# A change to a kernel

A Trainium2 kernel in Tile. Each change is traced through the code before it is run; then its result is given, and at the end why.

## The reference

~~~python
import math
import jax, jax.numpy as jnp
from jax import lax
import numpy as np
D_MODEL = 1024
BATCH = 1
SEQ = 2048
DEPTH = 1
HEAD_DIM = 128
HEADS_PER_GROUP = 4
DILATED_GROUPS = ((128, 1), (512, 4), (2048, 16))
N_GROUPS = 3
N_ATTN_HEADS = N_GROUPS * HEADS_PER_GROUP
QKV_WIDTH = N_ATTN_HEADS * HEAD_DIM
ATTN_WIDTH = HEADS_PER_GROUP * HEAD_DIM
CONV_WIDTH = D_MODEL
CONV_K = 3
N_BUCKETS = 32
MAX_EXACT = 16
MAX_DISTANCE = 2048
BLOCK = 128
DEEPNORM_ALPHA = (2.0 * DEPTH) ** 0.25
DEEPNORM_BETA = (8.0 * DEPTH) ** -0.25
LN_EPS = 1e-5
NEG_INF = -1e30
COL_WIDTHS = (QKV_WIDTH, QKV_WIDTH, QKV_WIDTH, ATTN_WIDTH,
              CONV_WIDTH, CONV_WIDTH, CONV_WIDTH, CONV_WIDTH,
              D_MODEL, D_MODEL)
IN_COLS = 4 * QKV_WIDTH // 4 * 3 // 3 * 1 * 3 + ATTN_WIDTH + 4 * CONV_WIDTH + 2 * D_MODEL
kernel_name = "hybrid_dilated_attn_shortconv_gated_merge"
def _split_cols(proj):
    offsets = []
    acc = 0
    for w in COL_WIDTHS[:-1]:
        acc += w
        offsets.append(acc)
    return jnp.split(proj, offsets, axis=-1)
def _t5_bucket(dist):
    n = jnp.maximum(dist, 1).astype(jnp.float32)
    large = MAX_EXACT + (jnp.log(n / MAX_EXACT) / math.log(MAX_DISTANCE / MAX_EXACT)
                         * (N_BUCKETS - MAX_EXACT)).astype(jnp.int32)
    large = jnp.minimum(large, N_BUCKETS - 1)
    return jnp.where(dist < MAX_EXACT, dist, large)
def _dilated_group_attention(q, k, v, bias_tab, window, dilation):
    bsz, seq, n_h, e = q.shape
    sub_len = seq // dilation
    n_blk = -(-sub_len // BLOCK)
    sub_pad = n_blk * BLOCK
    n_steps = window // dilation
    def to_sub(t):
        t = t.reshape(bsz, sub_len, dilation, n_h, e).transpose(0, 2, 3, 1, 4)
        return jnp.pad(t, ((0, 0), (0, 0), (0, 0), (0, sub_pad - sub_len), (0, 0)))
    def band(t):
        t = jnp.pad(t, ((0, 0), (0, 0), (0, 0), (BLOCK, 0), (0, 0)))
        t = t.reshape(bsz, dilation, n_h, n_blk + 1, BLOCK, e)
        return jnp.concatenate([t[:, :, :, :-1], t[:, :, :, 1:]], axis=4)
    qb = to_sub(q).reshape(bsz, dilation, n_h, n_blk, BLOCK, e)
    kb = band(to_sub(k))
    vb = band(to_sub(v))
    a_idx = jnp.arange(BLOCK)[:, None]
    b_idx = jnp.arange(2 * BLOCK)[None, :]
    steps = a_idx + BLOCK - b_idx
    key_sub = jnp.arange(n_blk)[:, None, None] * BLOCK - BLOCK + b_idx[None]
    valid = ((steps >= 0) & (steps <= n_steps))[None] & (key_sub >= 0)
    bucket = _t5_bucket(jnp.maximum(steps, 0) * dilation)
    bias = bias_tab[bucket].transpose(2, 0, 1).astype(jnp.float32)
    s = jnp.einsum('bdhnqe,bdhnke->bdhnqk', qb, kb).astype(jnp.float32) * (HEAD_DIM ** -0.5)
    s = s + bias[None, None, :, None]
    s = jnp.where(valid[None, None, None], s, NEG_INF)
    lse = jax.nn.logsumexp(s, axis=-1)
    p = jnp.exp(s - lse[..., None]).astype(v.dtype)
    o = jnp.einsum('bdhnqk,bdhnke->bdhnqe', p, vb)
    o = o.reshape(bsz, dilation, n_h, sub_pad, e)[:, :, :, :sub_len]
    lse = lse.reshape(bsz, dilation, n_h, sub_pad)[..., :sub_len]
    o = o.transpose(0, 3, 1, 2, 4).reshape(bsz, seq, n_h, e)
    lse = lse.transpose(0, 3, 1, 2).reshape(bsz, seq, n_h)
    return o, lse
def _layer_norm(x, g, b):
    xf = x.astype(jnp.float32)
    mu = jnp.mean(xf, axis=-1, keepdims=True)
    var = jnp.mean(jnp.square(xf - mu), axis=-1, keepdims=True)
    return ((xf - mu) * lax.rsqrt(var + LN_EPS) * g + b).astype(x.dtype)
def setup_inputs(seed: int = 0) -> dict:
    key = jax.random.key(seed)
    ks = jax.random.split(key, 14)
    f32 = jnp.float32
    x = jax.random.normal(ks[0], (BATCH, SEQ, D_MODEL), f32)
    c = jax.random.normal(ks[1], (BATCH, D_MODEL), f32)
    w_ada = jax.random.normal(ks[2], (DEPTH, D_MODEL, 3 * D_MODEL), f32) * (0.1 * D_MODEL ** -0.5)
    b_ada = jax.random.normal(ks[3], (DEPTH, 3 * D_MODEL), f32) * 0.01
    n_cols = sum(COL_WIDTHS)
    col_scale = np.ones((n_cols,), np.float32)
    col_scale[2 * QKV_WIDTH:3 * QKV_WIDTH] = DEEPNORM_BETA
    w_in = jax.random.normal(ks[4], (DEPTH, D_MODEL, n_cols), f32) * (D_MODEL ** -0.5) * jnp.asarray(col_scale)
    conv_w = jax.random.normal(ks[5], (DEPTH, CONV_K, CONV_WIDTH), f32) * (CONV_K ** -0.5)
    conv_b = jax.random.normal(ks[6], (DEPTH, CONV_WIDTH), f32) * 0.01
    rel_bias = jax.random.normal(ks[7], (N_BUCKETS, N_ATTN_HEADS), f32) * 0.5
    w_attn_out = jax.random.normal(ks[8], (DEPTH, ATTN_WIDTH, D_MODEL), f32) * (ATTN_WIDTH ** -0.5) * DEEPNORM_BETA
    w_conv_out = jax.random.normal(ks[9], (DEPTH, CONV_WIDTH, D_MODEL), f32) * (CONV_WIDTH ** -0.5) * DEEPNORM_BETA
    w_o = jax.random.normal(ks[10], (DEPTH, D_MODEL, D_MODEL), f32) * (D_MODEL ** -0.5) * DEEPNORM_BETA
    ln_g = 1.0 + jax.random.normal(ks[11], (DEPTH, D_MODEL), f32) * 0.01
    ln_b = jax.random.normal(ks[12], (DEPTH, D_MODEL), f32) * 0.01
    return {"x": x, "c": c, "w_ada": w_ada, "b_ada": b_ada, "w_in": w_in,
            "conv_w": conv_w, "conv_b": conv_b, "rel_bias": rel_bias,
            "w_attn_out": w_attn_out, "w_conv_out": w_conv_out, "w_o": w_o,
            "ln_g": ln_g, "ln_b": ln_b}
def reference(x, c, w_ada, b_ada, w_in, conv_w, conv_b, rel_bias,
              w_attn_out, w_conv_out, w_o, ln_g, ln_b):
    bsz, seq, _ = x.shape
    for layer in range(DEPTH):
        mod = jax.nn.silu(c) @ w_ada[layer] + b_ada[layer]
        shift, scale, gate = jnp.split(mod, 3, axis=-1)
        h = x * (1.0 + scale[:, None]) + shift[:, None]
        proj = h @ w_in[layer]
        q, k, v, g_attn, u, b_gate, c_gate, g_conv, m_attn, m_conv = _split_cols(proj)
        q = q.reshape(bsz, seq, N_ATTN_HEADS, HEAD_DIM)
        k = k.reshape(bsz, seq, N_ATTN_HEADS, HEAD_DIM)
        v = v.reshape(bsz, seq, N_ATTN_HEADS, HEAD_DIM)
        outs, lses = [], []
        for gi, (window, dilation) in enumerate(DILATED_GROUPS):
            hs = slice(gi * HEADS_PER_GROUP, (gi + 1) * HEADS_PER_GROUP)
            o_g, lse_g = _dilated_group_attention(q[:, :, hs], k[:, :, hs], v[:, :, hs],
                                                  rel_bias[:, hs], window, dilation)
            outs.append(o_g)
            lses.append(lse_g)
        o_all = jnp.stack(outs, axis=0)
        wts = jax.nn.softmax(jnp.stack(lses, axis=0), axis=0)
        o = jnp.sum(wts[..., None].astype(o_all.dtype) * o_all, axis=0).reshape(bsz, seq, ATTN_WIDTH)
        a_out = (o * jax.nn.silu(g_attn)) @ w_attn_out[layer]
        z = c_gate * u
        zp = jnp.pad(z, ((0, 0), (CONV_K - 1, 0), (0, 0)))
        cw = conv_w[layer]
        y_conv = (cw[0] * zp[:, :-2] + cw[1] * zp[:, 1:-1] + cw[2] * zp[:, 2:]) + conv_b[layer]
        s_out = (b_gate * y_conv * jax.nn.silu(g_conv)) @ w_conv_out[layer]
        merged = jax.nn.sigmoid(m_attn) * a_out + jax.nn.sigmoid(m_conv) * s_out
        y = merged @ w_o[layer]
        x = _layer_norm(DEEPNORM_ALPHA * x + (1.0 + gate[:, None]) * y, ln_g[layer], ln_b[layer])
    return x
_drawn_inputs = setup_inputs
def setup_inputs(seed=0):
    import zlib
    import numpy as np
    out = dict(_drawn_inputs(seed))
    spreads = {}
    factors = {'c': 3.084,
     'w_ada': 3.014,
     'b_ada': 8.0,
     'conv_b': 27.478,
     'rel_bias': 8.0,
     'w_attn_out': 7.581,
     'ln_g': 32.143,
     'ln_b': 32.633}
    for name, (base, spread) in spreads.items():
        noise = np.random.default_rng([zlib.crc32(name.encode()), seed]).standard_normal(out[name].shape)
        drawn = base * np.exp(spread * noise) if base else spread * noise
        out[name] = __import__('jax').numpy.asarray(drawn.astype(out[name].dtype))
    for name, factor in factors.items():
        out[name] = (out[name] * factor).astype(out[name].dtype)
    return out
~~~

## The kernel

This version passes the check below. Parts that the changes do not touch are left out, as marked.

~~~python
import math
from contextlib import ExitStack, contextmanager
import numpy as np
import concourse.bass as bass
import concourse.tile as tile
from concourse import mybir
from concourse.masks import make_identity
from concourse._compat import with_exitstack
F32 = mybir.dt.float32
F32R = mybir.dt.float32r
AF = mybir.ActivationFunctionType
ALU = mybir.AluOpType
AX = mybir.AxisListType
P = 128
DM = 1024
SEQ = 2048
KT = DM // P
CH = 512
NCH = SEQ // CH
NH = 4
DILATIONS = (1, 4, 16)
N_BUCKETS = 32
MAX_EXACT = 16
MAX_DISTANCE = 2048
QSCALE = 128.0 ** -0.5
ALPHA = 2.0 ** 0.25
LN_EPS = 1e-5
MASKED = 1e30
LAG = 384
W_Q, W_K, W_G, W_U, W_B, W_C, W_GC, W_MA, W_MC = 0, 12, 24, 28, 36, 44, 52, 60, 68
def bucket_rows():
    oh = np.zeros((N_BUCKETS + 1, 3, LAG), np.float32)
    y = np.arange(LAG)
    u = 255 - y
    ok = (u >= 0) & (u <= 128)
    for g, dil in enumerate(DILATIONS):
        dist = np.maximum(u, 0) * dil
        n = np.maximum(dist, 1).astype(np.float32)
        large = MAX_EXACT + (np.log(n / np.float32(MAX_EXACT)) / np.float32(math.log(MAX_DISTANCE / MAX_EXACT))
                             * np.float32(N_BUCKETS - MAX_EXACT)).astype(np.int32)
        b = np.where(dist < MAX_EXACT, dist, np.minimum(large, N_BUCKETS - 1))
        oh[b[ok], g, y[ok]] = -1.0
# ... lines 43 to 49 stand in the diff
        return psum1.tile([P, CH], F32, tag=tag, bufs=bufs, name=tag)
    def load_raw(src):
        raw = wp.tile([P, DM], F32, name="raw", bufs=2)
        SP.dma_start(raw, src)
        return raw
    def split_unit(raw):
        hi = wp.tile([P, DM], F32R, name="whi", bufs=4)
        lo = wp.tile([P, DM], F32R, name="wlo", bufs=4)
# ... lines 58 to 65 stand in the diff
        def pre():
            for k in range(KT):
                xs = hp.tile([P, CH], F32, name="xs", bufs=3)
                SP.dma_start(xs, src[:, k, :])
                V.tensor_scalar(xs, xs, scp[:, k:k + 1], mod[:, 0, k:k + 1], op0=ALU.mult, op1=ALU.add)
                parts_of(xs, store)
        return pre
    def prep_rows(srcs, store):
        def pre():
            for src in srcs:
                xs = hp.tile([P, CH], F32, name="xs", bufs=3)
                SP.dma_start(xs, src)
                parts_of(xs, store)
        return pre
    segs = []
    later = {}
    def seg(srcs, fn, pre=None):
        segs.append([srcs, fn, pre])
    def after(i, fn):
        later.setdefault(i, []).append(fn)
    def run_segs():
        raws, units = {}, {}
        n_raw = n_unit = 0
        for i in range(len(segs)):
            while n_raw < min(i + 5, len(segs)):
                raws[n_raw] = [load_raw(s) for s in segs[n_raw][0]]
                n_raw += 1
                while n_unit < min(i + 3, n_raw):
                    if segs[n_unit][2] is not None:
                        segs[n_unit][2]()
                    units[n_unit] = [split_unit(r) for r in raws.pop(n_unit)]
                    n_unit += 1
            while n_unit < min(i + 3, len(segs)):
                if segs[n_unit][2] is not None:
                    segs[n_unit][2]()
                units[n_unit] = [split_unit(r) for r in raws.pop(n_unit)]
                n_unit += 1
            segs[i][1](i, *units.pop(i))
            for f in later.pop(i, []):
                f()
        while later:
            for f in later.pop(min(later)):
                f()
        segs.clear()
    def gemm(unit, rhs, base=0):
        ps = bank("mm", 3)
        for k, xk in enumerate(rhs):
            sl = slice((base + k) * P, (base + k + 1) * P)
            pass3(ps, [t[:, sl] for t in unit], xk, k == 0, k == len(rhs) - 1)
        return ps
    def pass3(o, a, b, start, stop):
        PE.matmul(o, a[0], b[0], start=start, stop=False)
        PE.matmul(o, a[0], b[1], start=False, stop=False)
        PE.matmul(o, a[1], b[0], start=False, stop=stop)
    def classes(t):
# ... lines 121 to 131 stand in the diff
        kr = kq.tile([P, P + CH], F32, name="kr", bufs=1)
        SP.dma_start(qr, qk_scr[g * NH + j, :, c * CH:(c + 1) * CH])
        SP.dma_start(kr[:, P - n0:], qk_scr[12 + g * NH + j, :, c * CH - n0:(c + 1) * CH])
        qh = kq.tile([P, CH], F32R, name="qh", bufs=2)
        kh = kq.tile([P, P + CH], F32R, name="kh", bufs=2)
        if g == 2:
            q, k = qh.bitcast(F32), kh[:, P:].bitcast(F32)
            S.activation(classes(q), classes_of(qr), AF.Copy, scale=-QSCALE)
            S.copy(classes(k), classes_of(kr[:, P:]))
            box["qk"] = q, k
            return
        ql = kq.tile([P, CH], F32R, name="ql", bufs=2)
        kl = kq.tile([P, P + CH], F32R, name="kl", bufs=2)
        S.activation(qh, qr, AF.Copy, scale=-QSCALE)
        V.scalar_tensor_tensor(ql, qr, -QSCALE, qh.bitcast(F32), op0=ALU.mult, op1=ALU.subtract)
        split(kh[:, P - n0:], kl[:, P - n0:], kr[:, P - n0:])
        box["qk"] = (qh, ql), (kh, kl)
    def attention(i, g, j, c, box, v, voff, vprev, st, done):
        P_t, keys, PT = [None] * 4, [None] * 4, {}
        vs = slice(voff, voff + P)
        def qk():
            q, k = box["qk"]
            for b0 in (0, 2):
                ps = bank("s", 2)
                rows = []
                for b in (b0, b0 + 1):
                    o = ps[:, (b - b0) * 256:(b - b0 + 1) * 256]
                    qs = slice(b * P, (b + 1) * P)
                    keys[b] = (b - 1, b)
                    w, src = slice(0, 256), slice(0, 256)
                    if g == 2:
                        keys[b] = (b,)
                        w, src = slice(P, 256), slice(0, P)
                        PE.matmul(o[:, src], q[:, qs], k[:, qs], start=True, stop=True)
                    else:
                        first = b == 0 and (g == 1 or c == 0)
                        ks = slice(b * P, (b + 2) * P)
                        if first:
                            keys[b] = (b,)
                            w, src = slice(P, 256), slice(0, P)
                            ks = slice(P, 3 * P)
                        pass3(o, [t[:, qs] for t in q], [t[:, ks] for t in k], True, True)
                    rows.append((b, w, o[:, src]))
                for b, w, sc in rows:
                    pt = pa.tile([P, 256], F32, name="p", bufs=8)
                    P_t[b] = pt
                    bias = nb[g][j][:, w] if g < 2 else nb[g][j]
                    col = j * 4 + b
                    V.tensor_tensor_reduce(pt[:, w], sc, bias, 1.0, 3e38, ALU.add, ALU.min,
                                           accum_out=st[:, 0, col:col + 1])
                    S.activation(pt[:, w], pt[:, w], AF.Exp, scale=-1.0, bias=st[:, 0, col:col + 1],
                                 accum_out=st[:, 1, col:col + 1])
# ... lines 184 to 189 left out
        def whole(name, ps, sl, bufs):
            t = pa.tile([P, CH], F32, name=name, bufs=bufs)
# ... lines 192 to 194 left out
        def parts(ps, n):
            hi = pa.tile([P, CH], F32R, name="pth", bufs=2)
            lo = pa.tile([P, CH], F32R, name="ptl", bufs=2)
            split(hi[:, :n], lo[:, :n], ps[:, :n])
            return hi, lo
        def tr():
            if g == 2:
                t = whole("ptf", transposed([(b, b) for b in range(4)]), slice(0, CH), 1)
# ... lines 203 to 211 left out
            t = whole("ptf", ps, slice(256, 384 + len(edge) * P), 1)
            PT[3] = t[:, :P]
            PT[-1] = t[:, P:256] if edge else None
        def pv():
# ... lines 216 to 220 left out
            else:
                for kb in (0, 2, 1):
                    pass3(ps[:, kb * P:(kb + 2) * P], [t[:, kb, vs] for t in v[:2]], PT[kb], kb == 0, False)
                if PT[-1] is not None:
# ... lines 225 to 227 left out
        after(i, qk)
        after(i + 1, tr)
        after(i + 2, pv)
    def heads_of(g, c, h, h_block, vprev, st, done):
        vts = []
        for pair in range(2):
            va = pa.tile([P, 3, 256], F32R, name="va", bufs=3)
            vb = pa.tile([P, 3, 256], F32R, name="vb", bufs=3) if g < 2 else None
            v3 = pa.tile([P, 256], F32, name=f"v3{pair}", bufs=2)
            vts.append((va, vb, v3))
            box = {}
            def vseg(i, *units, b0, box=box, va=va, vb=vb, v3=v3):
                if units:
                    box["u"] = units
                ps = bank("mm", 3)
                for b in (b0, b0 + 1):
                    o = ps[:, (b - b0) * 256:(b - b0 + 1) * 256]
                    for k in range(KT):
                        hi, lo = box["u"][k // 4]
                        sl = slice((k % 4) * 256, (k % 4 + 1) * 256)
                        pass3(o, [h_block(t, b) for t in h[k]], (hi[:, sl], lo[:, sl]), k == 0, k == KT - 1)
# ... lines 249 to 251 left out
                if g == 2:
                    S.copy(dst.bitcast(F32), src)
                else:
                    split(dst, vb[:, b0:b0 + n].rearrange("p b k -> p (b k)"), src)
                if n == 1:
                    S.copy(v3, ps[:, 256:])
            for b0 in (0, 2):
                i = len(segs)
                seg([w_v[g, pair, 0], w_v[g, pair, 1]] if b0 == 0 else [],
                    lambda i, *units, b0=b0, vseg=vseg: vseg(i, *units, b0=b0))
            for n in range(2):
                j, at = 2 * pair + n, i + 1 + n
                qk_box = {}
                after(at - 2, lambda j=j, qk_box=qk_box: load_qk(g, j, c, qk_box))
# ... lines 266 to 294 stand in the diff
        ps = bank("pt", 2)
        PE.transpose(ps[:32, :P], st.rearrange("p s c -> p (s c)"), ident)
        rows = pm.tile([32, P], F32, name="rows", bufs=2)
        V.tensor_copy(rows, ps[:32, :P])
        write(rows)
    def pre_all(first, src, h, g):
        make = prep(src, h)
        def pre():
            if g is not None:
                load_nb(g)
            make()
        segs[first][2] = pre
    for c in range(NCH):
        h = []
        first = len(segs)
        for g in (1, 2):
            st = kq.tile([P, 2, 16], F32, name="st", bufs=3)
            def done(j, ps, g=g, c=c, st=st):
                ot = pm.tile([P, CH], F32, name=f"o0{j % 2}")
# ... lines 314 to 317 left out
                SP.dma_start(o_scr[g - 1, j, :, c].rearrange("b p n -> p b n"),
                             ot.rearrange("p (b n) -> p b n", b=4))
                if j < NH - 1:
                    return
                def write(rows):
                    for s in range(2):
                        for jj in range(NH):
                            r = rows[s * 16 + jj * 4:s * 16 + jj * 4 + 4, :]
                            if g == 1:
                                SP.dma_start(st_scr[0, :, jj, :, s, c, :],
                                             r.rearrange("b (k n) -> b k n", k=4))
                            else:
                                for b in range(4):
                                    SP.dma_start(
                                        st_scr[1, b, jj, :, s, c, :].rearrange("k (r a) -> r k a", r=4),
# ... lines 333 to 342 left out
    for c in range(NCH):
        h = []
        first = len(segs)
        st = kq.tile([P, 2, 16], F32, name="st", bufs=3)
        o0, box = [None] * NH, {}
        def done(j, ps, c=c, st=st, o0=o0, box=box):
            o0[j] = pm.tile([P, CH], F32, name=f"o0{j}")
            V.tensor_copy(o0[j], ps)
            if j < NH - 1:
                return
            def write(rows):
                for s in range(2):
                    SP.dma_start(st0_scr[c, s], rows[s * 16:(s + 1) * 16, :])
            stats_out(st, write)
            al = pm.tile([NH * 4, 2, 3, P], F32, name="al")
            SP.dma_start(al[:, :, 0, :], st0_scr[c].rearrange("s j n -> j s n"))
            for g in (1, 2):
                raw = pm.tile([NH * 4, 2, P], F32, name="alr", bufs=2)
                SP.dma_start(raw, st_scr[g - 1, c].rearrange("j k s c n -> (j k) s (c n)"))
                for s in range(2):
                    if g == 1:
                        V.tensor_copy(al[:, s, g, :].rearrange("j (n c) -> j c n", c=4),
                                      raw[:, s, :].rearrange("j (c n) -> j c n", c=4))
                    else:
                        V.tensor_copy(al[:, s, g, :].rearrange("j (a r c) -> j c r a", r=4, c=4),
                                      raw[:, s, :].rearrange("j (c r a) -> j c r a", r=4, c=4))
            nm = pm.tile([NH * 4, P], F32, name="nm")
# ... lines 370 to 373 left out
            S.activation(al[:, 0], al[:, 0], AF.Exp)
# ... lines 375 to 380 left out
            SP.dma_start(al_scr[c].rearrange("g j n -> j g n"), al[:, 0])
        def merge(j, c=c, o0=o0):
            alpha = []
            for g in range(3):
                ab = pm.tile([P, CH], F32, name="ab", bufs=3)
                t = al_scr[c, g, j * 4]
                SP.dma_start(ab, bass.AP(tensor=t.tensor, offset=t.offset, ap=[[0, P], [1, CH]]))
                alpha.append(ab)
            ab = alpha[0]
            V.tensor_mul(o0[j], o0[j], ab)
            for g in (1, 2):
                og = pm.tile([P, 4, P], F32, name="og", bufs=2)
                SP.dma_start(og, o_scr[g - 1, j, c].rearrange("c p n -> p c n"))
                av = alpha[g].rearrange("p (n c) -> p c n", c=4)
                V.tensor_mul(av, av, og)
                V.tensor_add(o0[j], o0[j], alpha[g])
            gt = pm.tile([P, CH], F32, name="gt", bufs=1)
# ... lines 398 to 413 stand in the diff
def layer_kernel(ctx: ExitStack, tc: tile.TileContext, x, xm, xn, cvec, wada, bada, w_main, w_v,
                 convw, convb, relb, onehot, w_ao, w_co, w_o, ln_g, ln_b, out):
    nc = tc.nc
    V, S, G, PE, SP = nc.vector, nc.scalar, nc.gpsimd, nc.tensor, nc.sync
    PAIR = 2 * CH
    dram = ctx.enter_context(tc.tile_pool(name="dram", bufs=1, space=bass.MemoryType.DRAM))
    const = ctx.enter_context(tc.tile_pool(name="const", bufs=1))
# ... lines 421 to 424 left out
    mod = const.tile([P, 3, KT], F32, name="mod")
    badat = const.tile([P, 3, KT], F32, name="badat")
    scp = const.tile([P, KT], F32, name="scp")
    cw = const.tile([P, KT, 4], F32, name="cw")
    powe = const.tile([P, 1], F32, name="powe")
    halo = const.tile([P, KT, 2], F32, name="halo")
    gate_acc = const.tile([P, 4], F32, name="gate_acc")
    lagd = dram.tile([3, NH, LAG], F32, name="lagd")
    nb_scr = dram.tile([3, NH, P, 256], F32, name="nb_scr")
    qk_scr = dram.tile([24, P, SEQ], F32, name="qk_scr")
    ga_scr = dram.tile([NH, P, SEQ], F32, name="ga_scr")
    o_scr = dram.tile([2, NH, NCH, NCH, P, P], F32, name="o_scr")
    st_scr = dram.tile([2, NCH, NH, 4, 2, NCH, 32], F32, name="st_scr")
    st0_scr = dram.tile([NCH, 2, NH * 4, P], F32, name="st0_scr")
    al_scr = dram.tile([NCH, 3, NH * 4, P], F32, name="al_scr")
# ... lines 440 to 480 stand in the diff
        b11, b12, b21, b22 = xa[:, :CH], xa[:, CH:PAIR], xb[:, :CH], xb[:, CH:PAIR]
        t1, t2, t4 = half(), half(), half()
        t_split(T, 1, i, b11)
        t_split(T, 2, i, b21)
        V.tensor_sub(t1, b12, b11)
        V.tensor_sub(t2, b22, t1)
# ... lines 487 to 493 left out
    def s_split(w, src, tag, bufs):
        n = src.shape[1]
        hi = w.tile([P, n], F32R, name=tag + "h", bufs=bufs)
        lo = w.tile([P, n], F32R, name=tag + "l", bufs=bufs)
        split(hi, lo, src)
        return hi, lo
    def stationary_parts(w, raw1, raw2, n):
        S_ = {}
        def put(p, pair, at):
            S_[p] = tuple(t[:, at * n:(at + 1) * n] for t in pair)
# ... lines 504 to 518 left out
        s4 = half()[:, :n]
# ... lines 520 to 529 left out
    def keep(bank):
        r = half()
        S.copy(r, bank)
# ... lines 533 to 555 left out
    def products_by_row(S_, T, rows, c11, c12, c21, c22):
# ... lines 557 to 562 left out
        r2, r3 = half(), half()
# ... lines 564 to 570 left out
    def flush(n=0):
        while len(todo) > n:
            todo.pop(0)()
    def load_parts(w, src1, src2, n):
        raws = []
        for src in ((src1, src2) if src2 is not None else (src1,)):
            raw = raw_tile()
            SP.dma_start(raw, src)
            raws.append(raw)
        if src2 is None:
            raws = [raws[0][:, :2 * n], raws[0][:, 2 * n:]]
        return stationary_parts(w, raws[0], raws[1], n)
    def step(w, src1, src2, n, uses, pre=None, how=None):
        S_ = load_parts(w, src1, src2, n)
        flush()
        if pre is not None:
            pre()
        for T, rows, consumer in uses:
            todo.append(lambda T=T, rows=rows, consumer=consumer: (how or products)(S_, T, rows, *consumer()))
    def sum_to(dst):
        return lambda r, bank: V.tensor_add(dst, r, bank)
    def t_rows(T, loads):
        def pre():
            for i, load in loads:
                xa, xb = big(), big()
# ... lines 596 to 598 left out
    def silu_c(cb, sg):
        SP.dma_start(cb, bcast_row(cvec, DM))
        S.activation(sg, cb, AF.Sigmoid)
        V.tensor_mul(cb, cb, sg)
    def dot_v(wt, cb, junk, acc):
        for q in range(4):
            sl = slice(q * 256, (q + 1) * 256)
            V.tensor_tensor_reduce(junk, wt[:, sl], cb[:, sl], 1.0, 0.0, ALU.mult, ALU.add,
                                   accum_out=acc[:, q:q + 1])
    def dot_g(wt, cb, acc):
        G.tensor_mul(wt, wt, cb)
        for q in range(4):
            sl = slice(q * 256, (q + 1) * 256)
            S.activation(wt[:, sl], wt[:, sl], AF.Copy, accum_out=acc[:, q:q + 1])
    def dot_end(m, k, acc):
        V.tensor_reduce(mod[:, m, k:k + 1], acc, axis=AX.X, op=ALU.add)
        V.tensor_add(mod[:, m, k:k + 1], mod[:, m, k:k + 1], badat[:, m, k:k + 1])
    def load_h(p, i):
        def load(xa, xb):
            for t, k in ((xa, i), (xb, i + 4)):
                for cc in range(2):
                    SP.dma_start(t[:, cc * CH:(cc + 1) * CH], xn[2 * p + cc, :, k, :])
                S.activation(t[:, :PAIR], t[:, :PAIR], AF.Identity, scale=scp[:, k:k + 1],
                             bias=mod[:, 0, k:k + 1])
        return load
    def bias_rows():
        rb, flip = const.tile([N_BUCKETS + 1, 3 * NH], F32, name="rb"), row()[:, :P]
        V.memset(rb, 1.0)
        SP.dma_start(rb[:N_BUCKETS], relb)
        for g in range(3):
            oh, lg = half(), half()
            SP.dma_start(oh[:N_BUCKETS + 1, :LAG], onehot[:, g])
            pl = ps_bank()
            PE.matmul(pl[:NH, :LAG], rb[:, g * NH:(g + 1) * NH], oh[:N_BUCKETS + 1, :LAG], start=True, stop=True)
            S.copy(lg[:NH, :LAG], pl[:NH, :LAG])
            SP.dma_start(lagd[g], lg[:NH, :LAG])
# ... lines 635 to 638 left out
    def bias_tiles(g, flip):
        w, hks = 256 if g < 2 else P, []
        for j0 in range(0, NH, 2):
            hk = half()
            hks.append(hk)
# ... lines 644 to 646 left out
                             bass.AP(tensor=t.tensor, offset=t.offset + 256 - w, ap=[[1, P], [1, w]]))
        def tiles():
            for j0, hk in zip(range(0, NH, 2), hks):
                r, pf = half(), ps_bank()
                for j in range(2):
                    PE.matmul(pf[:, j * 256:j * 256 + w], flip, hk[:, j * 256:j * 256 + w], start=True, stop=True)
                for j in range(2):
# ... lines 654 to 660 stand in the diff
        cb = row()
        with tc.tile_pool(name="ada", bufs=1, reuse_waits="tile") as ada:
            silu_c(cb, big()[:, :DM])
            SP.dma_start(badat, bada)
            def first_h(i):
                def load(xa, xb):
                    for t, k in ((xa, i), (xb, i + 4)):
                        ws = []
                        for m in (1, 0):
                            wt = ada.tile([P, DM], F32, name="wt", bufs=5)
                            SP.dma_start(wt, wada[m, k])
                            ws.append(wt)
# ... lines 673 to 677 left out
                            dot_g(ws[1], cb, acc[:, 1])
                        dot_end(1, k, acc[:, 0])
                        V.tensor_scalar_add(scp[:, k:k + 1], mod[:, 1, k:k + 1], 1.0)
                        dot_end(0, k, acc[:, 1])
                    load_h(0, i)(xa, xb)
                return load
            S0 = load_parts(w, w_main[W_Q + NH], w_main[W_Q + NH + 1], CH)
# ... lines 685 to 690 stand in the diff
        SP.dma_start(cw[:, :, 3], convb)
        def gate_part(k):
            if k == 0:
                cbox.append(row())
                silu_c(cbox[0], big()[:, :DM])
            wt = raw_tile()
            SP.dma_start(wt, wada[2, k])
            dot_v(wt, cbox[0], half()[:, :256], gate_acc)
# ... lines 699 to 701 left out
        for p in range(2):
# ... lines 703 to 706 left out
            order = [u + g * NH + j for g in (1, 2, 0) for u in (W_Q, W_K) for j in (0, 2)]
            for u in order:
                def heads(u=u, p=p):
                    local = u % (3 * NH) < NH
                    m = [big()[:, :PAIR] for _ in range(2)]
                    def put(k, at):
                        def f(r, bank):
                            if local:
                                V.tensor_add(m[k][:, at * CH:(at + 1) * CH], r, bank)
                            else:
                                V.tensor_add(m[k].rearrange("q (c n a) -> q c n a", c=4, n=2)[:, :, at],
                                             r.rearrange("q (a c) -> q c a", c=4),
                                             bank.rearrange("q (a c) -> q c a", c=4))
                            if (k, at) not in ((0, 1), (1, 0)):
                                return
                            if local:
                                SP.dma_start(qk_scr[u + k, :, p * PAIR:(p + 1) * PAIR], m[k])
                            else:
                                SP.dma_start(qk_scr[u + k].rearrange("q (c s a) -> q c s a", c=4, s=2)[:, :, p],
# ... lines 726 to 729 left out
                if p == 0 and u == W_Q + NH:
                    todo.append(lambda heads=heads, T=T: products_by_row(S0, T, range(4), *heads()))
# ... lines 732 to 734 left out
                if p == 0 and u == W_K + 2 * NH:
                    flips.append(bias_rows())
                if p == 0 and u in (W_Q, W_Q + 2, W_K):
                    todo.append(bias_tiles((W_Q, W_Q + 2, W_K).index(u), flips[0]))
            for j in range(0, NH, 2):
                def silus(j=j, p=p):
                    m = [big()[:, :PAIR] for _ in range(2)]
                    def put(k, at):
                        def f(r, bank):
                            s, o = half(), m[k][:, at:at + CH]
                            V.tensor_add(o, r, bank)
                            S.activation(s, o, AF.Sigmoid)
                            V.tensor_mul(o, o, s)
                            if (k, at) in ((0, CH), (1, 0)):
                                SP.dma_start(ga_scr[j + k, :, p * PAIR:(p + 1) * PAIR], m[k])
# ... lines 750 to 752 left out
            for n in range(KT):
                box = {}
                def conv(box=box, n=n):
                    z = box["z"] = big()
                    V.tensor_copy(z[:, 0:2], halo[:, n, :])
                    def zmul(at):
                        def f(r, bank):
                            t = half()
                            V.tensor_add(t, r, bank)
                            V.tensor_mul(z[:, 2 + at:2 + at + CH], t, z[:, 2 + at:2 + at + CH])
                        return f
                    def u1(r, bank):
                        V.tensor_add(z[:, 2 + CH:2 + PAIR], r, bank)
                        V.tensor_mul(z[:, 2 + CH:2 + PAIR], z[:, 2 + CH:2 + PAIR], box["c1"])
                        V.tensor_copy(halo[:, n, :], z[:, PAIR:PAIR + 2])
                        y = box["y"] = big()[:, :PAIR]
                        S.activation(y, z[:, 0:PAIR], AF.Identity, scale=cw[:, n, 0:1], bias=cw[:, n, 3:4])
                        V.scalar_tensor_tensor(y, z[:, 1:PAIR + 1], cw[:, n, 1:2], y, op0=ALU.mult, op1=ALU.add)
                        V.scalar_tensor_tensor(y, z[:, 2:PAIR + 2], cw[:, n, 2:3], y, op0=ALU.mult, op1=ALU.add)
                    def c1(r, bank):
                        box["c1"] = half()
                        V.tensor_add(box["c1"], r, bank)
                    return sum_to(z[:, 2:2 + CH]), u1, zmul(0), c1
                def gates(box=box, n=n, p=p):
                    g = big()[:, :PAIR]
                    y = box["y"]
                    def g1(r, bank):
                        V.tensor_add(g[:, CH:], r, bank)
                        V.tensor_mul(y, y, g)
                        S.activation(g, g, AF.Sigmoid)
                        V.tensor_mul(y, y, g)
                        V.tensor_mul(y, y, box["b"])
                        SP.dma_start(y_scr[p, n], y)
                    def bs(at):
                        def f(r, bank):
                            V.tensor_add(box["b"][:, at:at + CH], r, bank)
                        return f
                    box["b"] = big()[:, :PAIR]
# ... lines 791 to 793 left out
            for d in range(KT):
                def mixes(p=p, d=d):
                    m = [big()[:, :PAIR] for _ in range(2)]
                    def out_(k):
                        S.activation(m[k], m[k], AF.Sigmoid)
                        SP.dma_start(sg_scr[p, k, d], m[k])
# ... lines 800 to 804 left out
                        out_(1)
                    if p == 0:
                        gate_part(d)
                    return sum_to(m[0][:, :CH]), c12, c21, sum_to(m[1][:, CH:])
                step(w, w_main[W_MA + d], w_main[W_MC + d], CH, [(T, range(4), mixes)])
        flush()
    with ExitStack() as stage:
# ... lines 812 to 821 stand in the diff
            if i == 0:
                gate_row = rows_["gate"] = row()
                for hh in range(2):
                    pg = ps_bank()
# ... lines 826 to 832 stand in the diff
                V.tensor_mul(t[:, :DM], t[:, :DM], rows_["gate"])
            if i == 3:
                for name, src in (("g", ln_g), ("b", ln_b)):
                    rows_[name] = row()
                    SP.dma_start(rows_[name], bcast_row(src, DM))
        return load
    pre = t_rows(T, [(i, load_w(i)) for i in range(4)])
# ... lines 840 to 861 stand in the diff
                    V.tensor_mul(z, z, rows_["g"])
                    G.tensor_add(z, z, rows_["b"])
                    SP.dma_start(out[rows, :], z)
                return f
            return put(0, 0, False), put(0, 1, True), put(1, 0, True), put(1, 1, False)
        step(w, mg_scr[tb].rearrange("q k t -> q (k t)"), mg_scr[tb + 1].rearrange("q k t -> q (k t)"),
             CH, [(T, range(4), norm)], pre, products_by_row if tb == 0 else None)
        pre = None
    flush()
def kernel(x, c, w_ada, b_ada, w_in, conv_w, conv_b, rel_bias, w_attn_out, w_conv_out, w_o, ln_g, ln_b):
# ... lines 872 to 876 left out
    aw = NH * P
# ... lines 878 to 882 left out
    cols += [3 * qkv + aw + i * DM for i in range(7)]
    q, k, v = (win[:, cols[i]:cols[i + 1]] for i in range(3))
    g_attn = win[:, cols[3]:cols[4]]
    u, bg, cg, gc, ma, mc = (win[:, cols[i]:cols[i] + DM] for i in range(4, 10))
    w_main = np.concatenate([stationary(w) for w in (q, k, g_attn, u, bg, cg, gc, ma, mc)])
    w_v = v.reshape(2, 4, P, 3, 2, 256).transpose(3, 4, 0, 2, 1, 5).reshape(3, 2, 2, P, DM)
    ao = stationary(np.asarray(w_attn_out)[0])
    ao = ao.reshape(4, 2, P, aw).transpose(0, 2, 1, 3).reshape(4, P, 2 * aw)
    wo = np.asarray(w_o)[0].reshape(4, 2, P, 2, CH).transpose(3, 0, 2, 1, 4).reshape(2, 4, P, 2 * CH)
    ins = {
        "x": x0,
        "xm": x0.reshape(CH, NCH, KT, P).transpose(1, 3, 2, 0),
        "xn": x0.reshape(NCH, CH, KT, P).transpose(0, 3, 2, 1),
        "cvec": np.asarray(c).reshape(1, DM),
        "wada": np.asarray(w_ada)[0].T.reshape(3, KT, P, DM),
        "bada": np.asarray(b_ada)[0].reshape(3, KT, P).transpose(2, 0, 1),
        "w_main": w_main,
        "w_v": w_v,
        "convw": np.asarray(conv_w)[0].reshape(3, KT, P).transpose(1, 2, 0),
        "convb": np.asarray(conv_b)[0].reshape(KT, P).T,
        "relb": np.asarray(rel_bias),
        "onehot": bucket_rows(),
        "w_ao": ao,
        "w_co": stationary(np.asarray(w_conv_out)[0]),
        "w_o": wo,
        "ln_g": np.asarray(ln_g).reshape(1, DM),
        "ln_b": np.asarray(ln_b).reshape(1, DM),
# ... lines 910 to 912 left out
    args = [nc.dram_tensor(n, t.shape, mybir.dt.from_np(t.dtype), kind="ExternalInput").ap()
            for n, t in ins.items()]
    args.append(nc.dram_tensor("out_y", (SEQ, DM), F32, kind="ExternalOutput").ap())
# ... lines 916 to 918 left out
    return r.results[0]["out_y"].reshape(1, SEQ, DM)
~~~

## The check

Each version is built for the chip and then run in the instruction-level simulator with its race detector on. The run must end, and the outputs must be finite and agree with the reference within bounds. A version can fail by a data race, a semaphore race, a deadlock, NaN or inf, wrong values, a read of memory that it has not written, or a refusal by the build. The simulator fills memory that was never written with NaN and refuses most reads of bytes that still belong to an earlier tile. Tile gives a tile its slot at its first write; tiles of one tag take their slots in the order in which the code first writes them, while other ready work may be reordered; a deadlock over slots is found when the kernel is built. The race detector takes semaphore waits and drains, with what follows from them, as order. Queue order serves between TensorE's matmuls and transposes, except in the row-tile case below; on another engine it does not order a compute instruction's write after an earlier compute instruction's read, whatever the distance. It also counts as data races, when nothing orders them, two engines on one PSUM bank and 32-partition quadrant, reads included; two matmuls from different row tiles of one tiling mode into one bank and quadrant; and two Pool instructions in which different Q7 cores both read or both write the same 16 partitions, the cores being counted from each operand's start partition. A wait on an engine's compute instruction covers its earlier compute instructions. Most reads of SBUF or PSUM bytes last written under another tensor's name are refused, padding included.

## Change 1, to the kernel above

~~~diff
--- before.py
+++ after.py
@@ -43,7 +43,7 @@
         oh[N_BUCKETS, g, ~ok] = MASKED
     return oh
 def attention_stage(tc, psum1, wp, hp, kq, pa, pm, split, ident, scp, mod, w_v, w_ao, w_co, xm, xn,
-                    qk_scr, nb_scr, ga_scr, o_scr, st_scr, st0_scr, al_scr, om_scr, y_scr, sg_scr, pa_scr, mg_scr):
+                    qk_scr, nb_scr, ga_scr, o_scr, st_scr, st0_scr, al_scr, om_scr, y_scr, sg_scr, mg_scr):
     nc = tc.nc
     V, S, G, PE, SP = nc.vector, nc.scalar, nc.gpsimd, nc.tensor, nc.sync
     def bank(tag, bufs):
@@ -58,8 +58,8 @@
         split(hi, lo, raw)
         return hi, lo
     def parts_of(xs, store):
-        hi = hp.tile([P, CH], F32R, name="hhi", bufs=13)
-        lo = hp.tile([P, CH], F32R, name="hlo", bufs=13)
+        hi = hp.tile([P, CH], F32R, name="hhi", bufs=14)
+        lo = hp.tile([P, CH], F32R, name="hlo", bufs=14)
         split(hi, lo, xs)
         store.append((hi, lo))
     def prep(src, store):
@@ -121,11 +121,12 @@
         return t.rearrange("p (r a) -> p r a", r=4)
     def classes_of(t):
         return t.rearrange("p (a r) -> p r a", r=4)
-    nb = [[kq.tile([P, P if g == 2 else 256], F32, name=f"nb{g % 2}{j}" if g < 2 else f"nb{g}{j}")
-           for j in range(NH)] for g in range(3)]
+    nb = [None] * 3
     def load_nb(g):
+        w = P if g == 2 else 256
+        nb[g] = [kq.tile([P, w], F32, name=f"nb{max(g, 1)}{j}") for j in range(NH)]
         for j in range(NH):
-            SP.dma_start(nb[g][j], nb_scr[g, j, :, :256 if g < 2 else P])
+            SP.dma_start(nb[g][j], nb_scr[g, j, :, :w])
     def load_qk(g, j, c, box):
         n0 = P if g == 0 and c > 0 else 0
         qr = kq.tile([P, CH], F32, name="qr", bufs=1)
@@ -266,29 +267,25 @@
                 attention(at, g, j, c, qk_box, vts[pair], n * P, vprev[pair] if vprev else None, st,
                           lambda ps, j=j: done(j, ps))
         return vts
-    def co_segs(c):
-        ys, at = [], slice((c % 2) * CH, (c % 2 + 1) * CH)
+    def out_segs(c):
+        os_, ys, at, box = [], [], slice((c % 2) * CH, (c % 2 + 1) * CH), {}
         for d in range(KT):
-            def coseg(i, unit, d=d):
-                sg = pm.tile([P, CH], F32, name="sg", bufs=2)
-                SP.dma_start(sg, sg_scr[c // 2, 1, d, :, at])
+            def gate(which, d=d):
+                sg = pm.tile([P, CH], F32, name=f"sg{which}", bufs=2)
+                SP.dma_start(sg, sg_scr[c // 2, which, d, :, at])
+                return sg
+            def coseg(i, unit, d=d, gate=gate):
+                sg = box["co"] = gate(1)
                 V.tensor_mul(sg, sg, gemm(unit, ys))
-                SP.dma_start(pa_scr[c // 2, d, :, at], sg)
-            seg([w_co[d]], coseg, prep_rows([y_scr[c // 2, k, :, at] for k in range(KT)], ys) if d == 0 else None)
-    def ao_segs(c):
-        os_, at, box = [], slice((c % 2) * CH, (c % 2 + 1) * CH), {}
-        for d in range(KT):
-            def aoseg(i, *units, d=d):
+            def aoseg(i, *units, d=d, gate=gate):
                 if units:
                     box["u"] = units[0]
-                sg = pm.tile([P, CH], F32, name="sg", bufs=2)
-                co = pm.tile([P, CH], F32, name="co", bufs=2)
-                SP.dma_start(sg, sg_scr[c // 2, 0, d, :, at])
-                SP.dma_start(co, pa_scr[c // 2, d, :, at])
+                sg = gate(0)
                 V.tensor_mul(sg, sg, gemm(box["u"], os_, base=(d % 2) * NH))
-                V.tensor_add(sg, sg, co)
+                V.tensor_add(sg, sg, box["co"])
                 SP.dma_start(mg_scr[c * 4:(c + 1) * 4, :, d, :].rearrange("b q t -> q b t"),
                              sg.rearrange("q (b t) -> q b t", t=P))
+            seg([w_co[d]], coseg, prep_rows([y_scr[c // 2, k, :, at] for k in range(KT)], ys) if d == 0 else None)
             seg([w_ao[d // 2]] if d % 2 == 0 else [], aoseg,
                 prep_rows([om_scr[c, :, j, :] for j in range(NH)], os_) if d == 0 else None)
     def stats_out(st, write):
@@ -398,16 +395,17 @@
             SP.dma_start(gt, ga_scr[j, :, c * CH:(c + 1) * CH])
             V.tensor_mul(o0[j], o0[j], gt)
             SP.dma_start(om_scr[c, :, j, :], o0[j])
+        if c == 0:
+            after(len(segs), lambda: load_nb(0))
         hb = lambda t, b: t[:, b * P:(b + 1) * P]
         v_prev = heads_of(0, c, h, hb, v_prev, st, done)
         for jj in range(NH):
             after(len(segs) + 3 + jj, lambda jj=jj, merge=merge: merge(jj))
         pre_all(first, xn[c], h, None)
-        co_segs(c)
         if c > 0:
-            ao_segs(c - 1)
-    ao_segs(NCH - 1)
-    for g in (1, 2, 0):
+            out_segs(c - 1)
+    out_segs(NCH - 1)
+    for g in (1, 2):
         load_nb(g)
     run_segs()
 @with_exitstack
@@ -440,41 +438,38 @@
     om_scr = dram.tile([NCH, P, NH, CH], F32, name="om_scr")
     y_scr = dram.tile([2, KT, P, PAIR], F32, name="y_scr")
     sg_scr = dram.tile([2, 2, KT, P, PAIR], F32, name="sg_scr")
-    pa_scr = dram.tile([2, KT, P, PAIR], F32, name="pa_scr")
     mg_scr = dram.tile([SEQ // P, P, KT, P], F32, name="mg_scr")
     def split(hi, lo, src):
         S.copy(hi, src)
         V.tensor_sub(lo, src, hi.bitcast(F32))
     rooms = {}
     @contextmanager
-    def block_products():
+    def block_products(*order):
         with ExitStack() as s:
+            rooms["stack"] = s
             rooms["ps"] = s.enter_context(tc.tile_pool(name="psum2", bufs=1, space=bass.MemoryType.PSUM,
                                                        reuse_waits="tile"))
-            rooms["work"] = s.enter_context(tc.tile_pool(name="work", bufs=1, reuse_waits="tile"))
-            rooms["t"] = s.enter_context(tc.tile_pool(name="tp", bufs=1, reuse_waits="tile"))
-            rooms["s"] = s
-            yield rooms["work"]
-    def t_pool(i):
-        if i < 3:
-            return rooms["t"]
-        if rooms.get("s3") is not rooms["s"]:
-            rooms["s3"] = rooms["s"]
-            rooms["t3"] = rooms["s"].enter_context(tc.tile_pool(name="tp3", bufs=1, reuse_waits="tile"))
-        return rooms["t3"]
+            for what in order:
+                open_room(what)
+            yield rooms["s"]
+    def open_room(what):
+        name = what if isinstance(what, str) else "t" + "".join(map(str, what))
+        pool = rooms["stack"].enter_context(tc.tile_pool(name=name, bufs=1, reuse_waits="tile"))
+        for key in ((what,) if isinstance(what, str) else what):
+            rooms[key] = pool
     def ps_bank():
         return rooms["ps"].tile([P, CH], F32, name="pb", bufs=8)
     def big():
-        return rooms["work"].tile([P, PAIR + 64], F32, name="big", bufs=4)
+        return rooms["prep"].tile([P, PAIR + 64], F32, name="big", bufs=4)
     def row():
-        return rooms["work"].tile([P, DM], F32, name="row", bufs=2)
+        return rooms["prep"].tile([P, DM], F32, name="row", bufs=2)
     def half():
-        return rooms["work"].tile([P, CH], F32, name="t", bufs=7)
+        return rooms["prep"].tile([P, CH], F32, name="t", bufs=7)
     def raw_tile():
-        return rooms["work"].tile([P, DM], F32, name="raw", bufs=3)
+        return rooms["s"].tile([P, DM], F32, name="raw", bufs=3)
     def t_split(T, p, i, src):
-        hi = t_pool(i).tile([P, CH], F32R, name=f"th{p}{i}")
-        lo = t_pool(i).tile([P, CH], F32R, name=f"tl{p}{i}")
+        hi = rooms[i].tile([P, CH], F32R, name=f"th{p}{i}")
+        lo = rooms[i].tile([P, CH], F32R, name=f"tl{p}{i}")
         split(hi, lo, src)
         T[p, i] = (hi, lo)
     def t_row(T, i, xa, xb):
@@ -654,7 +649,7 @@
                     S.copy(r[:, j * 256:j * 256 + w], pf[:, j * 256:j * 256 + w])
                     SP.dma_start(nb_scr[g, j0 + j, :, :w], r[:, j * 256:j * 256 + w])
         return tiles
-    with block_products() as w:
+    with block_products("s", "prep", (0, 1, 2)) as w:
         V.memset(halo, 0.0)
         V.memset(powe, -0.5)
         T = {}
@@ -685,6 +680,7 @@
             t_rows(T, [(i, first_h(i)) for i in range(3)])()
             xa, xb = big(), big()
             first_h(3)(xa, xb)
+        open_room((3,))
         t_row(T, 3, xa, xb)
         for n in range(KT):
             SP.dma_start(cw[:, n, :3], convw[n])
@@ -812,10 +808,10 @@
         psum1 = stage.enter_context(tc.tile_pool(name="psum", bufs=1, space=bass.MemoryType.PSUM,
                                                  reuse_waits="tile"))
         pool = lambda name: stage.enter_context(tc.tile_pool(name=name, bufs=1, reuse_waits="tile"))
-        wp, hp, kq, pa, pm = (pool(n) for n in ("wp", "hp", "kq", "pa", "pm"))
+        wp, hp, pm, kq, pa = (pool(n) for n in ("wp", "hp", "pm", "kq", "pa"))
         attention_stage(tc, psum1, wp, hp, kq, pa, pm, split, ident, scp, mod, w_v, w_ao, w_co, xm, xn,
-                        qk_scr, nb_scr, ga_scr, o_scr, st_scr, st0_scr, al_scr, om_scr, y_scr, sg_scr, pa_scr, mg_scr)
-    w = ctx.enter_context(block_products())
+                        qk_scr, nb_scr, ga_scr, o_scr, st_scr, st0_scr, al_scr, om_scr, y_scr, sg_scr, mg_scr)
+    w = ctx.enter_context(block_products("s", (1, 2, 3), (0,), "prep"))
     T, rows_ = {}, {}
     def load_w(i):
         def load(xa, xb):
@@ -826,7 +822,7 @@
                     for k in range(4):
                         PE.transpose(pg[:, k * P:(k + 1) * P],
                                      mod[:, 2, hh * 4 + k:hh * 4 + k + 1].to_broadcast([P, P]), ident)
-                    S.copy(gate_row[:, hh * CH:(hh + 1) * CH], pg)
+                    S.activation(gate_row[:, hh * CH:(hh + 1) * CH], pg, AF.Copy, scale=1.0 / ALPHA)
             for t, k in ((xa, i), (xb, i + 4)):
                 for hh in range(2):
                     SP.dma_start(t[:, hh * CH:(hh + 1) * CH], w_o[hh, k // 2, :, (k % 2) * CH:(k % 2 + 1) * CH])
@@ -840,22 +836,27 @@
     for tb in range(0, SEQ // P, 2):
         def norm(tb=tb):
             zs = [big()[:, :DM] for _ in range(2)]
+            ss = [w.tile([P, 4], F32, name=f"ss{k}", bufs=2) for k in range(2)]
             def put(k, hh, last):
                 def f(r, bank):
-                    z = zs[k]
+                    z, sums = zs[k], ss[k]
                     hs = slice(hh * CH, (hh + 1) * CH)
                     rows = slice((tb + k) * P, (tb + k + 1) * P)
                     xr = half()
                     SP.dma_start(xr, x[rows, hs])
                     V.tensor_add(z[:, hs], r, bank)
-                    V.scalar_tensor_tensor(z[:, hs], xr, ALPHA, z[:, hs], op0=ALU.mult, op1=ALU.add)
+                    V.tensor_tensor_reduce(z[:, hs], xr, z[:, hs], 1.0, 0.0, ALU.add, ALU.add,
+                                           accum_out=sums[:, hh:hh + 1])
                     if not last:
                         return
                     mv = w.tile([P, 4], F32, name="mv", bufs=2)
-                    o = raw_tile()
-                    S.activation(o, z, AF.Copy, scale=-1.0 / DM, accum_out=mv[:, 0:1])
-                    S.activation(o, z, AF.Square, bias=mv[:, 0:1], accum_out=mv[:, 1:2])
-                    V.tensor_scalar(mv[:, 1:2], mv[:, 1:2], 1.0 / DM, LN_EPS, op0=ALU.mult, op1=ALU.add)
+                    V.tensor_add(mv[:, 0:1], sums[:, 0:1], sums[:, 1:2])
+                    V.tensor_scalar(mv[:, 0:1], mv[:, 0:1], -1.0 / DM, 0.0, op0=ALU.mult, op1=ALU.add)
+                    for h2 in range(2):
+                        S.activation(half(), z[:, h2 * CH:(h2 + 1) * CH], AF.Square, bias=mv[:, 0:1],
+                                     accum_out=sums[:, 2 + h2:3 + h2])
+                    V.tensor_add(mv[:, 1:2], sums[:, 2:3], sums[:, 3:4])
+                    V.tensor_scalar(mv[:, 1:2], mv[:, 1:2], 1.0 / DM, LN_EPS / ALPHA ** 2, op0=ALU.mult, op1=ALU.add)
                     G.tensor_tensor(mv[:, 2:3], mv[:, 1:2], powe, op=ALU.pow)
                     V.tensor_mul(mv[:, 3:4], mv[:, 0:1], mv[:, 2:3])
                     S.activation(z, z, AF.Identity, scale=mv[:, 2:3], bias=mv[:, 3:4])
~~~

### Trace

1. Hunks in order.
 - Signature: `pa_scr` is removed.
 - `parts_of`: tags hhi and hlo go from 13 to 14 slots.
 - `nb`: tiles are made inside `load_nb`; groups 0 and 1 share tags nb10 to nb13, and group 2 uses nb20 to nb23.
 - `co_segs` and `ao_segs` become `out_segs`: 16 segments alternating co and ao, tags sg0 and sg1, co result kept in SBUF.
 - Second chunk loop: `load_nb(0)` is deferred, `co_segs(c)` is gone, `out_segs(c - 1)` runs only for c > 0 and once at the end.
 - Pools: `pa_scr` goes; rooms "s", "prep", (0,1,2), (3,) replace work, tp, tp3.
 - `open_room((3,))` follows the `ada` block.
 - Attention pools are reordered; the final stage opens its rooms in another order.
 - Gate row is scaled by 1/ALPHA on evacuation.
 - Norm: row sums come from `tensor_tensor_reduce`, squares in two halves, epsilon divided by ALPHA².

2. Removal of `pa_scr`. The printed signature, call, allocation and both uses go together. `box["co"]` is set in `coseg` d and read in `aoseg` d, the next segment. Tag sg1 has two slots, and each co tile is last read by that `V.tensor_add`, so coseg d+2 reuses a slot whose reader was emitted two segments earlier.

3. Does sharing nb10 to nb13 let group 0 overwrite a bias still needed by group 1? Let f be the first segment of group 1 in chunk 3. `heads_of` adds four segments (two pairs times two b0). Pair 1 ends at i = f+3, so its heads have at = f+4 and f+5, and `after(i, qk)` in `attention` puts the last group 1 bias read at f+5. Group 2 takes f+4 to f+7, so the second loop begins at F = f+8. `after(len(segs), lambda: load_nb(0))` emits at F. Group 0's first `qk` is at F+2. Old readers precede the new writes, and `nb[g][j]` is looked up inside `qk`, so the new tiles are found. The name f"nb{max(g, 1)}{j}" with bufs=1 makes the new tile wait for the old one's release.

4. Slots hhi/hlo. `run_segs` runs the preparation of segment s at i = s-2, since `while n_unit < min(i + 3, len(segs))` admits n_unit = i+2. For a chunk with heads at H to H+3, ys is prepared at i = H+2 and os_ at i = H+3. The h tiles hold 8 slots, so 6 of the 8 ys tiles fit at once; the last two wait for h to be released by the vseg of H+3. That vseg needs only units already split (its `seg` has an empty source list), and ready work may pass the blocked split. Then ys 8 + os_ 4 = 12 of 14. The next h is prepared at H+18, with 2 slots free; the rest come after co d=7 at that same segment. No slot cycle appears.

5. Who writes om_scr before os_ reads it? Reader: `prep_rows([om_scr[c, :, j, :] for j in range(NH)], os_)`, whose `SP.dma_start(xs, src)` is emitted by the preparation. Writer: `SP.dma_start(om_scr[c, :, j, :], o0[j])` in `merge`, placed by `after(len(segs) + 3 + jj, ...)` after `heads_of`.
 - c = 0: heads are F to F+3, len(segs) = F+4, so merges for chunk 0 are emitted after F+7, F+8, F+9 and F+10. No output segments follow, because `if c > 0` is false.
 - c = 1: heads are F+4 to F+7. `out_segs(0)` starts at F+8: coseg d=0 is F+8, aoseg d=0 is F+9, and the latter carries the os_ preparation.

6. Run `run_segs` there. After i = F+6, n_unit is F+9. At i = F+7, n_raw goes from F+11 to F+12, and the inner loop has n_unit = F+9 < min(F+10, F+12), so `segs[n_unit][2]()` runs now. It emits the four reads of om_scr[0, :, 0..3, :]. Only afterwards come `segs[i][1](i, *units.pop(i))` and `for f in later.pop(i, [])`, whose list at F+7 holds `merge(0)`; the other three come at F+8 to F+10. All four reads precede all four writes in program order.

7. Could the order be saved by dependency tracking? Dependencies follow the order of emitted accesses, so these reads carry no read-after-write edge to `merge`; the later writes would at most wait for the reads. The old code put `co_segs(0)` at F+4 to F+11 and `ao_segs(0)` from F+24, with its preparation at F+22, well after F+10. Removing `co_segs(c)` from chunk 0 removed that distance.

8. Could an earlier write have filled the bytes? om_scr is a single DRAM tile, and the printed code's only writer of it is `merge`. Chunk 0 is the first merged, so nothing has written even one byte of om_scr when the read is emitted. In fact j = 3's `pv` is at (F+3+2)+2 = F+7, also after the reads.

9. Other chunks. c = 2 heads start at F+24; chunk 1 merges sit at F+11 to F+14, while `out_segs(1)` begins at F+28 and its os_ preparation is at F+27. Chunk 3 has sixteen segments of `out_segs(2)` between its heads and `out_segs(3)`. Only chunk 0 is exposed.

10. Rooms. `row`, `half`, `big` use "prep" and `raw_tile` uses "s"; both orders open them. Key 3 is opened before `t_row(T, 3, ...)`, and the second block reopens (1,2,3) and (0,). Full space totals cannot be formed with lines left out.

11. Norm arithmetic. Dividing the residual by ALPHA leaves the normalised value unchanged with epsilon over ALPHA²; `xr + z` with z scaled by the gate row/ALPHA matches. Sums columns 0, 1 are written by both `put` halves before `last`: products call order is in left-out lines, but z itself already needs both halves. The gate evacuation is a ScalarE read of fp32 PSUM into SBUF, legal by the Trainium skill's PSUM access table.

12. Weighing. The om_scr read in step 6 is fixed by program order on every schedule: the first os_ loads take never-written DRAM, and their contents would be NaN if allowed onward. The forecast is a failure as a read of unwritten memory; NaN further on or a builder objection to an unplaced tile are lesser ways for the same fault to show.

Verdict before the run: it reads memory that it has not written, or goes out of bounds (chance of passing: 4 in 100).

### Result

The version produced NaN or inf.

~~~text
NonfiniteError: om_scr_80 has 65536 nan elements, 100%
~~~

## Trying a fix

Step 6 found it. The 65536 NaN elements, 100%, are one 128 x 512 read of `om_scr[c, :, j, :]` for chunk 0. The preparation must follow F+10; four empty segments before `out_segs(0)` move it from F+7 to F+11, keeping alternation and buffers.

~~~diff
--- before.py
+++ after.py
@@ -403,4 +403,7 @@
             after(len(segs) + 3 + jj, lambda jj=jj, merge=merge: merge(jj))
         pre_all(first, xn[c], h, None)
+        if c == 1:
+            for _ in range(4):
+                seg([], lambda i: None)
         if c > 0:
             out_segs(c - 1)
~~~

With `coseg` 0 at F+12 and `aoseg` 0 at F+13, the os_ preparation runs at F+11, after `merge(3)` at F+10, so its reads depend on the writes. Empty segments take no tiles, and the failing version already built, so space is unchanged. Later chunks only shift. The remaining risk is a fault behind the NaN, in the shared bias tags or the new norm, or a changed slot order. Chance of passing: 82 in 100.

The patched version passed the check.

The pass confirms that moving the os_ preparation behind the chunk 0 merges cures the fault; the patched version was not run on a chip. "The preparation must follow F+10" holds only while the merges stay at F+7 to F+10. The patch gives up four segment turns, empty of output products, between chunk 1's heads and `out_segs(0)`. Spacing `aoseg` 0 further behind `coseg` 0 is another place to mend. Emitting the merges earlier would not be enough alone: they read `al_scr`, which `done` for j = 3 writes at F+7, after the preparation there.

## Why change 1 failed

The rule is Tile's: dependencies follow emitted order, so a read emitted first never waits for a later write. Before the change, the segments of `co_segs(0)` and `co_segs(1)` kept chunk 0's os_ preparation, at F+22, behind its merges.

On a chip the loads would take stale DRAM bytes in place of chunk 0's attention output, so the code implies wrong results there too (not run).

The trace in hindsight. Step 6 decided it, with step 5's merge positions.

Step 2 is false in a count: coseg d+2's slot is said to have a reader "emitted two segments earlier". With alternating segments, `aoseg` d is at offset 2d+1 and coseg d+2 at 2d+4, so it is three; the safety conclusion stands.

Step 7 is too narrow in "Removing `co_segs(c)` from chunk 0 removed that distance". With only those eight segments gone, the preparation would be at F+14, still after F+10. The move to F+7 also needs the alternation, which leaves one `coseg` in place of the eight segments of `co_segs(1)` ahead of the first `aoseg`.

Step 12 forecast "a read of unwritten memory" and ranked "NaN further on" among "lesser ways"; the run was reported as NaN, found in `om_scr` itself and not further on.

The first result settles that the build accepted this program, which bears out step 4, since a deadlock over slots is found when the kernel is built. Steps 10 and 11 rested partly on left-out lines. The patched version leaves the rooms and the norm as the change made them, and its pass supports both.

To carry over. When work is moved between segments of a software pipeline that prepares segments ahead, recount for every chunk, the first and the last included, the emission point of each prefetch read against its writer's: here the prefetch runs two segments before the consumer, and program order alone makes the dependency.
